# A change to a kernel

A Trainium2 kernel in Tile for eight cores. Each change is traced through the code before it is run; then its result is given, and at the end why.

## The inputs

From the reference program:

~~~python
D_MODEL = 1024
BATCH = 1
SEQ = 512
DEPTH = 2
HEAD_DIM = 64
A_HEADS = 8
A_KV_HEADS = 2
B_GROUPS = ((128, 1), (512, 4), (2048, 16))
B_HEADS_PER_GROUP = 4
B_HEADS = len(B_GROUPS) * B_HEADS_PER_GROUP
GRID_W = 64
ROPE_THETA = 10000.0
Q_BLOCK = 128
N_EXPERTS = 16
N_GROUPS = 4
EXPERTS_PER_GROUP = N_EXPERTS // N_GROUPS
TOP_K = 2
D_EXPERT = 256
LN_EPS = 1e-5
RMS_EPS = 1e-6
DN_ALPHA = (2.0 * DEPTH) ** 0.25
DN_BETA = (8.0 * DEPTH) ** -0.25
A_Q = A_HEADS * HEAD_DIM
A_KV = A_KV_HEADS * HEAD_DIM
B_W = B_HEADS * HEAD_DIM
B_OUT = B_HEADS_PER_GROUP * HEAD_DIM
N_IN = A_Q + 2 * A_KV + 3 * B_W + 2 * D_MODEL
IN_SPLITS = (A_Q, A_Q + A_KV, A_Q + 2 * A_KV, A_Q + 2 * A_KV + B_W,
             A_Q + 2 * A_KV + 2 * B_W, A_Q + 2 * A_KV + 3 * B_W)
kernel_name = "hybrid_gqa_dilated_moe_encoder"
_drawn_inputs = setup_float32
def setup_float32(seed: int = 0) -> dict:
    key = jax.random.key(0)
    ks = jax.random.split(key, 24)
    f32 = jnp.float32
    n = lambda k, shape, sc: jax.random.normal(k, shape, f32) * sc
    d = D_MODEL
    return {
        "x": n(ks[0], (BATCH, SEQ, d), 1.0),
        "c": n(ks[1], (BATCH, d), 1.0),
        "w_ada": n(ks[2], (DEPTH, d, 6 * d), 0.5 * d ** -0.5),
        "b_ada": n(ks[3], (DEPTH, 6 * d), 0.02),
        "w_in": n(ks[4], (DEPTH, d, N_IN), d ** -0.5),
        "q_norm_g": 1.0 + n(ks[5], (DEPTH, HEAD_DIM), 0.02),
        "k_norm_g": 1.0 + n(ks[6], (DEPTH, HEAD_DIM), 0.02),
        "w_branch_a": n(ks[7], (DEPTH, A_Q, d), A_Q ** -0.5),
        "w_branch_b": n(ks[8], (DEPTH, B_OUT, d), B_OUT ** -0.5),
        "w_out": n(ks[9], (DEPTH, d, d), DN_BETA * d ** -0.5),
        "ln1_g": 1.0 + n(ks[10], (DEPTH, d), 0.02),
        "ln1_b": n(ks[11], (DEPTH, d), 0.02),
        "w_router": n(ks[12], (d, N_EXPERTS), d ** -0.5),
        "router_bias": n(ks[13], (N_EXPERTS,), 0.01),
        "w_exp_gate": n(ks[14], (DEPTH, N_EXPERTS, d, D_EXPERT), d ** -0.5),
        "w_exp_up": n(ks[15], (DEPTH, N_EXPERTS, d, D_EXPERT), d ** -0.5),
        "w_exp_down": n(ks[16], (DEPTH, N_EXPERTS, D_EXPERT, d), DN_BETA * D_EXPERT ** -0.5),
        "ln2_g": 1.0 + n(ks[17], (DEPTH, d), 0.02),
        "ln2_b": n(ks[18], (DEPTH, d), 0.02),
    }
def setup_float32(seed=0):
    import zlib
    import numpy as np
    out = dict(_drawn_inputs(seed))
    spreads = {}
    factors = {'b_ada': 4.042, 'q_norm_g': 25.739, 'k_norm_g': 25.245, 'router_bias': 3.338}
    for name, (base, spread) in spreads.items():
        noise = np.random.default_rng([zlib.crc32(name.encode()), seed]).standard_normal(out[name].shape)
        drawn = base * np.exp(spread * noise) if base else spread * noise
        out[name] = __import__('jax').numpy.asarray(drawn.astype(out[name].dtype))
    for name, factor in factors.items():
        out[name] = (out[name] * factor).astype(out[name].dtype)
    return out
def setup_inputs():
    return {k: jnp.asarray(v).astype(jnp.bfloat16) for k, v in setup_float32(0).items()}
~~~

## The kernel

This version passes the check below. Parts that the changes do not touch are left out, as marked.

~~~python
import numpy as np
import ml_dtypes
import concourse.bass as bass
from concourse import mybir
BF = mybir.dt.bfloat16
F32 = mybir.dt.float32
ALU = mybir.AluOpType
ACTF = mybir.ActivationFunctionType
AX = mybir.AxisListType
G = [list(range(8))]
ALPHA = float((2.0 * 2) ** 0.25)
LN_EPS = 1e-5
# ... lines 13 to 15 left out
def _consts():
    bf = ml_dtypes.bfloat16
    ident = np.eye(128, dtype=np.float32).astype(bf)
    r = np.arange(4)[None, :]
    m = np.arange(128)[:, None]
    t = 4 * m + r
    row = (t // 64).astype(np.float32)
    col = (t % 64).astype(np.float32)
    inv = (10000.0 ** (-np.arange(0, 32, 2, dtype=np.float32) / 32)).astype(np.float32)
    ang = np.concatenate([row[..., None] * inv, col[..., None] * inv], -1)
    cos = np.repeat(np.cos(ang), 2, axis=-1)
    sin = np.repeat(np.sin(ang), 2, axis=-1)
    sgn = np.tile(np.array([-1.0, 1.0], np.float32), 32)
    sin = sin * sgn
    rope = np.stack([cos, sin], 1)
    rope = rope.astype(np.float32)
    BIG = 1e30
    dtab = np.zeros((2, 128, 2, 768), np.float32)
    mm = np.arange(128)
    for h in range(2):
        for rho in range(2):
            cl = 2 * h + rho
            tq = 4 * mm + cl
            tk0 = np.concatenate([4 * mm + rr for rr in range(4)])
            off = np.abs(tq[:, None] - tk0[None, :])
            dtab[h, :, rho, 0:512] = np.where(off <= 64, off, BIG)
            off = np.abs(tq[:, None] - tq[None, :])
            dtab[h, :, rho, 512:640] = np.where(off <= 256, off, BIG)
            dtab[h, :, rho, 640:768] = np.where(off % 16 == 0, off, BIG)
    dtab = dtab.astype(bf)
    slopes = 2.0 ** (-8.0 * np.arange(1, 13, dtype=np.float64) / 12)
    sl = np.zeros((8, 128, 3), np.float32)
    for c in range(8):
        for g in range(3):
            sl[c, :, g] = -slopes[g * 4 + c % 4]
    sel = np.zeros((8, 16, 256), np.float32)
    for c in range(8):
# ... lines 53 to 63 stand in the diff
    sl_d = nc.inline_tensor(sl_np, name="c_slopes")
    sel_d = nc.inline_tensor(sel_np, name="c_sel")
    pid = nc.sync.partition_id()
    pidv = nc.vector.partition_id()
    V, S, P_, T, SY = nc.vector, nc.scalar, nc.gpsimd, nc.tensor, nc.sync
    import contextlib
    with contextlib.ExitStack() as es:
        cp = es.enter_context(tc.sbuf_pool(name="const", bufs=1))
        wp = es.enter_context(tc.sbuf_pool(name="w", bufs=1))
        ap = es.enter_context(tc.sbuf_pool(name="act", bufs=1))
        pp = es.enter_context(tc.psum_pool(name="ps", bufs=1))
        def psA(dt=F32, shape=(128, 512)):
            return pp.tile(list(shape), dt, tag="psA", bufs=4, name="psA")
        def psB(dt=F32, shape=(128, 512)):
            return pp.tile(list(shape), dt, tag="psB", bufs=4, name="psB")
        DEP = mybir.DependencyInfo(mybir.DependencyClass.Sync, mybir.DependencyReason.DATA)
        def after(dmas, inst):
            for x in dmas:
                tc.add_manual_dep(x.ins, inst.ins.name, DEP, reason="load order")
        vec0 = cp.tile([104, 128], BF, name="vec0")
        vec1 = cp.tile([64, 128], BF, name="vec1")
        ident = cp.tile([128, 128], BF, name="ident")
        S.dma_start(out=vec0[0:8, :], in_=ins["c"][0].rearrange("(k p) -> k p", p=128))
        S.dma_start(out=ident[:], in_=ident_d[:, :])
        S.dma_start(out=vec0[8:104, :], in_=ins["b_ada"][:, :].rearrange("l (k p) -> (l k) p", p=128))
        wa0 = ap.tile([128, 8, 256], BF, tag="actt", bufs=1, name="wa0")
        w_ada = ins["w_ada"]
        SY.dma_start(out=wa0[:], in_=w_ada[0][:, bass.ds(pid * 256, 256)].rearrange("(k p) n -> p k n", p=128))
        xo = ap.tile([64, 1024], BF, tag="xo", bufs=1, name="xo")
        SY.dma_start(out=xo[:], in_=ins["x"][0].rearrange("(h i r) d -> h r i d", h=2, r=4)
                     [bass.ds(pid % 2, 1), bass.ds(pid // 2, 1)].rearrange("a b i d -> (a b i) d"))
        gqk = cp.tile([128, 2, 2, 64], BF, name="gqk")
        def small_loads():
            r = []
# ... lines 98 to 104 stand in the diff
        W = [dict(), dict()]
        def qkv_tiles(l):
            d = W[l]
            d["tok"] = wp.tile([128, 8, 384], BF, tag="wtok", bufs=1, name="wtok")
            d["ft"] = wp.tile([128, 8, 384], BF, tag="wft", bufs=1, name="wft")
        def load_slices(l, which, cols):
            src = w_in[l].rearrange("(k p) n -> p k n", p=128)
            r = []
            for o, c in cols:
                r.append(SY.dma_start(out=W[l][which][:, :, o:o + 64], in_=src[:, :, bass.ds(c, 64)]))
# ... lines 115 to 123 left out
        def load_gate(l):
# ... lines 125 to 127 left out
            return [SY.dma_start(out=d["gt"][:, :, 128 * i:128 * i + 128], in_=src[:, :, bass.ds(pid * 128 + (3072 + 1024 * i), 128)])
                    for i in range(2)]
        def load_out(l):
            d = W[l]
            d["pa"] = wp.tile([128, 4, 1024], BF, tag="wpa", bufs=1, name="wpa")
            d["pb"] = wp.tile([128, 4, 1024], BF, tag="wpb", bufs=1, name="wpb")
            d["wo"] = wp.tile([128, 8, 1024], BF, tag="wo", bufs=1, name="wo")
            r = [SY.dma_start(out=d["pa"][:], in_=ins["w_branch_a"][l].rearrange("(p q) n -> p q n", q=4))]
            for h in range(2):
                r.append(SY.dma_start(out=d["pb"][64 * h:64 * h + 64], in_=ins["w_branch_b"][l].rearrange("(p q) n -> p q n", q=4)))
            wsrc = ins["w_out"][l].rearrange("(k p) n -> p k n", p=128)
            for h in range(4):
                r.append(SY.dma_start(out=d["wo"][:, 2 * h:2 * h + 2], in_=wsrc[:, 2 * h:2 * h + 2]))
            return r
        def load_moe(l):
# ... lines 143 to 146 left out
            r = []
            for e in range(2):
                for nm, key in (("w_exp_gate", "wg"), ("w_exp_up", "wu")):
                    r.append(SY.dma_start(out=d[key][:, e], in_=ins[nm][l][bass.ds(pid * 2 + e, 1)].rearrange("a (k p) n -> p (a k) n", p=128)))
            for e in range(2):
                r.append(SY.dma_start(out=d["wd"][:, e], in_=ins["w_exp_down"][l][bass.ds(pid * 2 + e, 1)].rearrange("a (k p) n -> p (a k) n", p=128)))
# ... lines 153 to 159 stand in the diff
        sel = cp.tile([16, 256], BF, name="sel")
        SY.dma_start(out=rope[:], in_=rope_d[:, :, :, :])
        load_ft(0)
        late = load_tok(0)
        late.append(SY.dma_start(out=slp[:], in_=sl_d[:, :, :][bass.ds(pid, 1)].rearrange("a p n -> p (a n)")))
        late.append(SY.dma_start(out=dtab[:], in_=dtab_d[:, :, :, :][bass.ds(pid // 4, 1)].rearrange("a p r n -> p (a r) n")))
        late += load_v(0)
        late += load_gate(0)
        wa1 = wp.tile([128, 8, 512], BF, tag="wg", bufs=1, name="wa1")
# ... lines 169 to 174 stand in the diff
        V.memset(onesm[:], 1.0 / 1024)
        mhalf = cp.tile([128, 64], F32, name="mhalf")
        P_.memset(mhalf[:], -0.5)
        ct = cp.tile([8, 128], F32, name="ct")
        cth = cp.tile([8, 128], F32, name="cth")
        tanh_c = S.activation(cth[:], vec0[0:8, :], ACTF.Tanh, scale=0.5)
        after(small_loads(), tanh_c)
        V.scalar_tensor_tensor(ct[:], cth[:], 1.0, vec0[0:8, :], op0=ALU.add, op1=ALU.mult)
        V.tensor_scalar(vec0[0:8, :], ct[:], 0.5, None, op0=ALU.mult)
        pv0 = psB(BF, (128, 104))
        T.transpose(pv0[:], vec0[:], ident[0:104, 0:104])
        vT0 = cp.tile([128, 104], BF, name="vT0")
        V.tensor_copy(vT0[:], pv0[:])
        mod = cp.tile([128, 2, 48], F32, name="mod")
        def mod_part(wt, ncol, dst, bias, name):
            pm = psB(F32, (128, ncol))
            for c in range(ncol):
                for k in range(8):
                    T.matmul(pm[:, c:c + 1], lhsT=wt[:, k, c * 128:(c + 1) * 128], rhs=vT0[:, k:k + 1], start=(k == 0), stop=(k == 7))
            ms = cp.tile([128, ncol], F32, name="ms" + name)
            V.tensor_copy(ms[:], pm[:])
            mr = cp.tile([128, 8, ncol], F32, name="mr" + name)
            with tc.collective(replica_groups=G, shared_outs=[mr[:]], sems=1) as cc:
                inc = cc.remote_dma_broadcast_einops(mr[:], ms[:], remote_sem=cc.sems[0], repeat="R p f -> S p R f")
                cc.wait_inc(cc.sems[0], inc, acquire=[mr[:]])
            V.tensor_tensor(dst, mr[:].rearrange("p r n -> p (r n)"), bias, op=ALU.add)
        mod_part(wa0, 2, mod[:, 0, 0:16], vT0[:, 8:24], "a")
        sc1p = cp.tile([128, 2, 2, 8], F32, name="sc1p")
        V.tensor_scalar(sc1p[:, 0, 0, :], mod[:, 0, 8:16], 1.0, None, op0=ALU.add)
        bst = cp.tile([64, 2, 6], F32, name="bst")
        for i in range(2):
            V.bn_stats(bst[:, i, :], xo[:, 512 * i:512 * i + 512])
        bag = cp.tile([64, 4], F32, name="bag")
        V.bn_aggr(bag[:, 0:2], bst[:])
        P_.tensor_scalar(bag[:, 2:3], bag[:, 1:2], LN_EPS, None, op0=ALU.add)
        P_.tensor_tensor(bag[:, 3:4], bag[:, 2:3], mhalf[0:64, 0:1], op=ALU.pow)
        xn = ap.tile([64, 1024], BF, tag="Sb", bufs=2, name="xn")
        xni = V.tensor_scalar(xn[:], xo[:], bag[:, 0:1], bag[:, 3:4], op0=ALU.subtract, op1=ALU.mult)
# ... lines 213 to 244 stand in the diff
            r = []
            for i in range(2):
                gv = gqk[:, l, i, :]
                r.append(eng.tensor_tensor(ropel[:, l, 0, :, i, :], rope[:, 0, :, :], gv.unsqueeze(1).to_broadcast([128, 4, 64]), op=ALU.mult))
                for par in range(2):
                    r.append(eng.tensor_tensor(ropel[:, l, 1, :, i, par::2], rope[:, 1, :, par::2],
                                      gv[:, 1 - par::2].unsqueeze(1).to_broadcast([128, 4, 32]), op=ALU.mult))
            after(r, hin)
        def make_bias():
            for g, (a, b) in enumerate(((0, 512), (512, 640), (640, 768))):
# ... lines 255 to 279 stand in the diff
                make_rope(V, 0)
                make_bias()
# ... lines 282 to 288 stand in the diff
            hw = ap.tile([128, 8, 256], BF, tag="hw", bufs=1, name="hw")
            V.tensor_copy(hw[:], hTf[:, :, bass.ds((pidv // 4) * 256, 256)])
            tok, ft = d["tok"], d["ft"]
            q0 = ap.tile([64, 256], BF, tag="q0", bufs=1, name="q0")
            q1 = ap.tile([64, 256], BF, tag="q1", bufs=1, name="q1")
            q2 = ap.tile([64, 256], BF, tag="q2", bufs=1, name="q2")
# ... lines 295 to 302 left out
            def tok_mm(hf):
                pA = psA(F32, (128, 2, 256))
                for i in range(2):
                    r = 2 * hf + i
                    for k in range(8):
                        T.matmul(pA[:, i, :], lhsT=hTf[:, k, r * 128:(r + 1) * 128], rhs=tok[:, k, 0:256], start=(k == 0), stop=(k == 7))
                return pA
            def rope_half(hf, pA):
                sq = ap.tile([128, 2, 128], F32, tag="sq", bufs=2, name="sq")
                S.activation(sq[:], pA[:, :, 0:128], ACTF.Square)
                S.activation(vtok[:, 2 * hf:2 * hf + 2, :], pA[:, :, 128:256], ACTF.Copy)
                ss = ap.tile([128, 4], F32, tag="ss", bufs=2, name="ss")
                V.reduce_sum(ss[:], sq[:].rearrange("p i (q e) -> p (i q) e", e=64), axis=AX.X)
                rs = ap.tile([128, 4], F32, tag="rs", bufs=2, name="rs")
                P_.tensor_scalar(ss[:], ss[:], 64 * RMS_EPS, None, op0=ALU.add)
                P_.tensor_tensor(rs[:], ss[:], mhalf[:, 0:4], op=ALU.pow)
# ... lines 319 to 322 left out
                V.tensor_tensor(t1[:], pA[:, :, 0:128], C, op=ALU.mult)
# ... lines 324 to 343 left out
            def exp_(src, w, nm, n):
                Pm = ap.tile([128, 768], BF, tag="Pm", bufs=3, name="Pm")
                sm = ap.tile([128, 2], F32, tag="smx", bufs=4, name="smx")
# ... lines 347 to 351 left out
            def b_soft(i, s):
                Sb = ap.tile([128, 768], F32, tag="Sb", bufs=2, name="Sb")
# ... lines 354 to 362 left out
            def a_soft(sc):
                nm = ap.tile([128, 1], F32, tag="nm", bufs=4, name="nm")
                V.tensor_reduce(nm[:], sc[:], axis=AX.X, op=ALU.max, negate=True)
                return exp_(sc[:], 512, nm[:], 512)
            def trans(Pd, nblk, act):
                Pm, dg = Pd
                pt = ap.tile([128, 6, 128], BF, tag="pt", bufs=3, name="pt")
# ... lines 370 to 386 left out
            p3 = psA()
            for k in range(8):
                T.matmul(p3[:], lhsT=ft[:, k, 256:384], rhs=hTf[:, k, :], start=(k == 0), stop=(k == 7))
            S.activation(k0[:], p3[0:64, :], ACTF.Copy)
            V.tensor_copy(k1[:], p3[64:128, bass.ds((pidv // 4) * 256, 256)])
            p1 = psA(F32, (128, 256))
            for k in range(8):
                T.matmul(p1[:], lhsT=ft[:, k, 0:128], rhs=hw[:, k, :], start=(k == 0), stop=(k == 7))
            S.activation(q0[:], p1[0:64, :], ACTF.Copy, scale=0.125)
            V.tensor_scalar(q1[:], p1[64:128, :], 0.125, None, op0=ALU.mult)
            p2 = psA(F32, (128, 256))
            for k in range(8):
                T.matmul(p2[:], lhsT=ft[:, k, 128:256], rhs=hw[:, k, :], start=(k == 0), stop=(k == 7))
            S.activation(q2[:], p2[0:64, :], ACTF.Copy, scale=0.125)
# ... lines 401 to 409 left out
            pV = psA(F32, (128, 2, 128))
            for i in range(2):
                for k in range(8):
                    T.matmul(pV[:, i, :], lhsT=hw[:, k, i * 128:(i + 1) * 128], rhs=tok[:, k, 256:384], start=(k == 0), stop=(k == 7))
            S.activation(v12[:], pV[:], ACTF.Copy)
            gate(0)
            if l == 0:
                pv1 = psB(BF, (128, 64))
                T.transpose(pv1[:], vec1[:], ident[0:64, 0:64])
                lnv = cp.tile([128, 4, 2, 8], F32, name="lnv")
# ... lines 420 to 425 stand in the diff
                T.transpose(pT[:, r * 128:(r + 1) * 128], qk_sb[:, r, :], ident[:])
            qT = ap.tile([64, 512], BF, tag="qT", bufs=1, name="qT")
            kT = ap.tile([64, 512], BF, tag="kT", bufs=1, name="kT")
            S.activation(kT[:], pT[64:128, :], ACTF.Copy)
            V.tensor_copy(qT[:], pT[0:64, :])
            ptB1 = trans(PB1, 6, True)
            oB = psA(F32, (128, 256))
# ... lines 433 to 438 left out
            with tc.collective(replica_groups=G, shared_outs=[gr[:]], sems=1) as cc:
                inc = cc.remote_dma_broadcast_einops(gr[:].rearrange("p r i t -> p r (i t)"), gs[:].rearrange("p r i t -> p r (i t)"),
                                                     remote_sem=cc.sems[0], rearrange="R p S f -> S p R f")
                cc.wait_inc(cc.sems[0], inc, acquire=[gr[:]])
            oA = psA(F32, (64, 512))
            pts = []
            for r in range(4):
                if r < 3:
                    PA.append(a_soft(sc[r + 1]))
                pts.append(trans(PA[r], 4, r % 2 == 0))
                if r < 2:
                    sc.append(a_scores(r + 2))
# ... lines 451 to 453 left out
            snd = S.activation(sendT[0:64, :], oA[:], ACTF.Copy)
# ... lines 455 to 457 left out
            with tc.collective(replica_groups=G, shared_outs=[rA[:], rB[:]], sems=2) as cc:
                incA = cc.remote_dma_broadcast_einops(rA[:], sendT[0:64, :], remote_sem=cc.sems[0],
                                                      rearrange="R (i q) (S t) -> S (R i) q t", sizes={"q": 4, "t": 64})
                incB = cc.remote_dma_broadcast_einops(rB[:], sendT[64:128, :], remote_sem=cc.sems[1],
                                                      rearrange="R (i q) (S t) -> S (R i) q t", sizes={"q": 4, "t": 64})
                cc.wait_inc(cc.sems[0], incA, acquire=[rA[:]])
                cc.wait_inc(cc.sems[1], incB, acquire=[rB[:]])
            after(load_moe(l), snd)
            pa = psA(F32, (128, 8, 64))
            pb = psA(F32, (128, 8, 64))
            for dst, w, src in ((pa, d["pa"], rA), (pb, d["pb"], rB)):
# ... lines 469 to 507 stand in the diff
                       for i in range(2)]
                qkv_tiles(1)
                nxt += load_ft(1) + load_tok(1) + load_v(1) + load_gate(1)
                after(nxt, hin2)
            hlo = ap.tile([128, 8, 64], BF, tag="hlo", bufs=1, name="hlo")
            P_.tensor_tensor(hlo[:], h2[:], hhi[:], op=ALU.subtract)
            plg = psB(F32, (64, 16))
            for n, hh in enumerate((hhi, hlo)):
                for k in range(8):
                    T.matmul(plg[:], lhsT=hh[:, k, :], rhs=wr[:, k, :], start=(n == 0 and k == 0), stop=(n == 1 and k == 7))
            rt = ap.tile([64, 12, 16], F32, tag="rt", bufs=1, name="rt")
            sco, selv = rt[:, 0, :], rt[:, 1, :]
            S.activation(rt[:, 2, :], plg[:], ACTF.Exp, scale=-1.0)
            V.tensor_scalar(rt[:, 2, :], rt[:, 2, :], 1.0, None, op0=ALU.add)
            V.reciprocal(sco, rt[:, 2, :])
            V.tensor_tensor(selv, sco, rb[:], op=ALU.add)
# ... lines 524 to 533 left out
            V.tensor_tensor(gr_, t1_, t2_, op=ALU.add)
            gm = rt[:, 5, 0:1]
            V.reduce_max(gm, gr_, axis=AX.X)
# ... lines 537 to 539 left out
            V.tensor_tensor(w4, s4, t2_.unsqueeze(2).to_broadcast([64, 4, 4]), op=ALU.is_ge)
            V.tensor_tensor(w4, w4, ig.unsqueeze(2).to_broadcast([64, 4, 4]), op=ALU.mult)
            V.tensor_tensor(rt[:, 7, :], rt[:, 6, :], sco, op=ALU.mult)
            dn = rt[:, 5, 8:9]
            V.reduce_sum(dn, rt[:, 7, :], axis=AX.X)
            V.reciprocal(rt[:, 5, 9:10], dn)
            cmb = ap.tile([64, 16], BF, tag="cmb", bufs=1, name="cmb")
            V.tensor_scalar(cmb[:], rt[:, 7, :], rt[:, 5, 9:10], None, op0=ALU.mult)
            pct = psB(BF, (16, 64))
            T.transpose(pct[:], cmb[:], ident[0:64, 0:64])
# ... lines 550 to 552 left out
            with tc.collective(replica_groups=G, shared_outs=[ctr[:]], sems=1) as cc:
                inc = cc.remote_dma_broadcast_einops(ctr[:], cts[:], remote_sem=cc.sems[0], repeat="R p t -> S p R t")
                cc.wait_inc(cc.sems[0], inc, acquire=[ctr[:]])
            h2f = h2T[:].rearrange("p k r t -> p k (r t)")
# ... lines 557 to 559 left out
            for e in range(2):
                for f in range(2):
                    pg, pu = psA(), psA()
                    for dst, w in ((pg, d["wg"]), (pu, d["wu"])):
                        for k in range(8):
                            T.matmul(dst[:], lhsT=w[:, e, k, f * 128:(f + 1) * 128], rhs=h2f[:, k, :], start=(k == 0), stop=(k == 7))
                    th = ap.tile([128, 512], F32, tag="tg", bufs=2, name="tg")
                    S.activation(th[:], pg[:], ACTF.Tanh, scale=0.5)
                    sl = ap.tile([128, 512], F32, tag="sl", bufs=2, name="sl")
                    V.scalar_tensor_tensor(sl[:], th[:], 1.0, pg[:], op0=ALU.add, op1=ALU.mult)
                    V.scalar_tensor_tensor(act[:, e, f, :], sl[:], 0.5, pu[:], op0=ALU.mult, op1=ALU.mult)
                pcb = psB()
                T.matmul(pcb[:], lhsT=sel[:, e * 128:(e + 1) * 128], rhs=ctr[:].rearrange("p r t -> p (r t)"), start=True, stop=True)
                S.activation(cb[:, e, :], pcb[:], ACTF.Copy)
                for f in range(2):
                    V.tensor_tensor(act[:, e, f, :], act[:, e, f, :], cb[:, e, :], op=ALU.mult)
            if l == 0:
# ... lines 577 to 588 stand in the diff
                    pyv = py[:].rearrange("p (s t) -> p s t", t=64)
                    if dd % 2 == 0:
                        S.activation(ys[:, :, dd, :], pyv, ACTF.Copy)
                    else:
                        V.tensor_copy(ys[:, :, dd, :], pyv)
                with tc.collective(replica_groups=G, shared_outs=[yr[:]], sems=1) as cc:
# ... lines 595 to 609 stand in the diff
        og = ap.tile([64, 1024], BF, tag="xo", bufs=1, name="og")
        V.tensor_copy(og[:], po[:].rearrange("p k d -> p (k d)"))
        oall = wp.tile([64, 8, 1024], BF, tag="wo", bufs=1, name="oall")
        with tc.collective(replica_groups=G, shared_outs=[oall[:]], sems=1) as cc:
            inc = cc.remote_dma_broadcast_einops(oall[:], og[:], remote_sem=cc.sems[0], repeat="R p f -> S p R f")
            cc.wait_inc(cc.sems[0], inc, acquire=[oall[:]])
        ov = out[0].rearrange("(h i r) d -> h r i d", h=2, r=4)
        for R in range(8):
            SY.dma_start(out=ov[R % 2, R // 2], in_=oall[:, R, :])
~~~

## The check

Each version is built for the chip and then run in the instruction-level simulator with its race detector on. The run must end, and the outputs must be finite and agree with the reference within bounds. A version can fail by a data race, a semaphore race, a deadlock, NaN or inf, wrong values, a read of memory that it has not written, or a refusal by the build. The simulator fills memory that was never written with NaN and refuses most reads of bytes that still belong to an earlier tile. Tile gives a tile its slot at its first write; tiles of one tag take their slots in the order in which the code first writes them, while other ready work may be reordered; a deadlock over slots is found when the kernel is built. The race detector takes semaphore waits and drains, with what follows from them, as order. Queue order serves between TensorE's matmuls and transposes, except in the row-tile case below; on another engine it does not order a compute instruction's write after an earlier compute instruction's read, whatever the distance. It also counts as data races, when nothing orders them, two engines on one PSUM bank and 32-partition quadrant, reads included; two matmuls from different row tiles of one tiling mode into one bank and quadrant; and two Pool instructions in which different Q7 cores both read or both write the same 16 partitions, the cores being counted from each operand's start partition. A wait on an engine's compute instruction covers its earlier compute instructions. Most reads of SBUF or PSUM bytes last written under another tensor's name are refused, padding included.

## Change 1, to the kernel above

~~~diff
--- before.py
+++ after.py
@@ -53,11 +53,14 @@
         for e in range(2):
             sel[c, 2 * c + e, e * 128:(e + 1) * 128] = 1.0
     sel = sel.astype(bf)
-    return ident, rope, dtab, sl, sel
+    eye4 = np.concatenate([np.eye(4, dtype=np.float32), -np.eye(4, dtype=np.float32)], 1)
+    return ident, rope, dtab, sl, sel, np.eye(128, dtype=np.float32), eye4
 def kernel(tc, ins, outs):
     nc = tc.nc
     out = outs[0]
-    ident_np, rope_np, dtab_np, sl_np, sel_np = _consts()
+    ident_np, rope_np, dtab_np, sl_np, sel_np, identf_np, eye4_np = _consts()
+    identf_d = nc.inline_tensor(identf_np, name="c_identf")
+    eye4_d = nc.inline_tensor(eye4_np, name="c_eye4")
     ident_d = nc.inline_tensor(ident_np, name="c_ident")
     rope_d = nc.inline_tensor(rope_np, name="c_rope")
     dtab_d = nc.inline_tensor(dtab_np, name="c_dtab")
@@ -98,7 +101,7 @@
             for l in range(2):
                 for i, nm in enumerate(["q_norm_g", "k_norm_g"]):
                     r.append(S.dma_start(out=gqk[:, l, i, :], in_=ins[nm][l].unsqueeze(0).to_broadcast([128, 64])))
-            for i, nm in enumerate(["ln1_g", "ln1_b", "ln2_g", "ln2_b"]):
+            for i, nm in enumerate(["ln1_g", "ln2_g", "ln1_b", "ln2_b"]):
                 r.append(S.dma_start(out=vec1[16 * i:16 * i + 16, :], in_=ins[nm][:, :].rearrange("l (k p) -> (l k) p", p=128)))
             return r
         w_in = ins["w_in"]
@@ -153,7 +156,7 @@
             return r
         qkv_tiles(0)
         rope = ap.tile([128, 2, 4, 64], F32, tag="ys", bufs=2, name="rope")
-        dtab = ap.tile([128, 2, 768], BF, tag="yr", bufs=2, name="dtab")
+        dtab = ap.tile([128, 2, 768], BF, tag="Sb", bufs=2, name="dtab")
         slp = cp.tile([128, 3], F32, name="slp")
         wr = cp.tile([128, 8, 16], BF, name="wr")
         rb = cp.tile([64, 16], BF, name="rb")
@@ -169,6 +172,10 @@
         late.append(SY.dma_start(out=wa1[:], in_=w_ada[0][:, bass.ds(pid * 512 + 2048, 512)].rearrange("(k p) n -> p k n", p=128)))
         late += load_out(0)
         late.append(SY.dma_start(out=sel[:], in_=sel_d[:, :, :][bass.ds(pid, 1)].rearrange("a p n -> p (a n)")))
+        identf = cp.tile([128, 128], F32, name="identf")
+        eye4 = cp.tile([4, 8], F32, name="eye4")
+        late.append(SY.dma_start(out=identf[:], in_=identf_d[:, :]))
+        late.append(SY.dma_start(out=eye4[:], in_=eye4_d[:, :]))
         late.append(SY.dma_start(out=wr[:], in_=ins["w_router"][:, :].rearrange("(k p) n -> p k n", p=128)))
         late.append(SY.dma_start(out=rb[:], in_=ins["router_bias"][:].unsqueeze(0).to_broadcast([64, 16])))
         onesm = cp.tile([128, 128], BF, name="onesm")
@@ -213,32 +220,145 @@
         pxn, pxm = psA(BF, (128, 5, 64)), psA(BF, (128, 3, 64))
         for k in range(8):
             T.transpose(pxn[:, k, :] if k < 5 else pxm[:, k - 5, :], xn[:, k * 128:(k + 1) * 128], ident[0:64, 0:64])
-        xT = ap.tile([128, 8, 64], F32, tag="xT", bufs=2, name="xT")
+        xT = ap.tile([128, 8, 64], F32, tag="xT", bufs=1, name="xT")
         def bk(v):
             return v.unsqueeze(2).to_broadcast([128, 8, 64])
         def bt(v):
             return v.unsqueeze(1).to_broadcast([128, 8, 64])
-        def layer_norm(t, dst):
+        NS = {}
+        def ln_setup():
+            lv = lnv[:].rearrange("p (c w) l k -> p c (w l) k", c=2)
+            g, b = lv[:, 0], lv[:, 1]
+            pr = cp.tile([128, 2, 4, 8], BF, name="pr")
+            V.tensor_copy(pr[:, 0], b)
+            V.tensor_copy(pr[:, 1], g)
+            p0 = psB(F32, (128, 64))
+            T.matmul(p0[:], lhsT=onesm[:], rhs=pr[:].rearrange("p a n k -> p (a n k)"), start=True, stop=True)
+            scl = cp.tile([128, 5, 4], F32, name="scl")
+            V.reduce_sum(scl[:, 0:2, :].rearrange("p a n -> p (a n)"), p0[:].rearrange("p (a k) -> p a k", k=8), axis=AX.X)
+            bc = cp.tile([128, 4, 8], F32, name="bc")
+            V.tensor_tensor(bc[:], b, scl[:, 0, :].unsqueeze(2).to_broadcast([128, 4, 8]), op=ALU.subtract)
+            pq = cp.tile([128, 3, 4, 8], BF, name="pq")
+            V.tensor_tensor(pq[:, 0], g, g, op=ALU.mult)
+            V.tensor_tensor(pq[:, 1], g, bc[:], op=ALU.mult)
+            V.tensor_tensor(pq[:, 2], bc[:], bc[:], op=ALU.mult)
+            p1 = psB(F32, (128, 96))
+            T.matmul(p1[:], lhsT=onesm[:], rhs=pq[:].rearrange("p a n k -> p (a n k)"), start=True, stop=True)
+            V.reduce_sum(scl[:, 2:5, :].rearrange("p a n -> p (a n)"), p1[:].rearrange("p (a k) -> p a k", k=8), axis=AX.X)
+            nsc = cp.tile([128, 5, 4], F32, name="nsc")
+            V.tensor_scalar(nsc[:], scl[:], -1.0, None, op0=ALU.mult)
+            svs = cp.tile([128, 3, 4, 8], BF, name="svs")
+            V.tensor_scalar(svs[:, 0], pr[:, 1], 1.0 / 1024, None, op0=ALU.mult)
+            V.tensor_scalar(svs[:, 1:3], pq[:, 0:2], 1.0 / 1024, None, op0=ALU.mult)
+            ag = cp.tile([128, 2, 4, 8], F32, name="ag")
+            V.tensor_scalar(ag[:, 0], g, ALPHA, None, op0=ALU.mult)
+            V.tensor_scalar(ag[:, 1], b, ALPHA, None, op0=ALU.mult)
+            NS.update(scl=scl, nsc=nsc, svs=svs, ag=ag, g=g, b=b, bc=bc)
+        def ln_consts(which, l, lm, wm):
+            n = 2 * which + l
+            o = 0 if wm == 0 else 24
+            Sv, sh = sc1p[:, lm, wm, :], mod[:, lm, o:o + 8]
+            V4 = cp.tile([128, 8, 4], F32, name="V4_%d" % n)
+            P_.tensor_tensor(V4[:, :, 0], NS["g"][:, n], Sv, op=ALU.mult)
+            P_.tensor_tensor(V4[:, :, 1], NS["bc"][:, n], Sv, op=ALU.mult)
+            P_.tensor_copy(V4[:, :, 2], Sv)
+            P_.tensor_copy(V4[:, :, 3], sh)
+            rc = ap.tile([4, 8, 128], F32, tag="rc", bufs=2, name="rc")
+            for h in range(2):
+                pt = psB(F32, (4, 4, 128))
+                for k in range(4):
+                    T.matmul(pt[:, k, :], lhsT=V4[:, 4 * h + k, :], rhs=identf[:], start=True, stop=True)
+                S.activation(rc[:, 4 * h:4 * h + 4, :], pt[:], ACTF.Copy)
+            return V4, rc
+        def ln_chain(emit_pair, xa, gvec, which, l, cst):
+            n = 2 * which + l
+            t = ap.tile([128, 8, 64], F32, tag="Sb", bufs=2, name="tt")
             st = ap.tile([128, 8, 2, 64], BF, tag="st", bufs=1, name="st")
-            S.activation(st[:, :, 0, :], t[:], ACTF.Copy)
-            S.activation(st[:, :, 1, :], t[:], ACTF.Square)
-            ps = psB(F32, (128, 128))
+            ps = [psB(F32, (128, 128)) for _ in range(4 if cst else 1)]
+            if cst:
+                tG = ap.tile([128, 8, 64], F32, tag="tG", bufs=1, name="tG")
+            def stats(j):
+                for k in (2 * j, 2 * j + 1):
+                    st_, sp_ = (k == 0), (k == 7)
+                    T.matmul(ps[0][:], lhsT=onesm[:], rhs=st[:, k].rearrange("p a t -> p (a t)"), start=st_, stop=sp_)
+                    if cst:
+                        sv = NS["svs"]
+                        T.matmul(ps[1][:], lhsT=sv[:, 1, n, k:k + 1].to_broadcast([128, 128]), rhs=st[:, k].rearrange("p a t -> p (a t)"), start=st_, stop=sp_)
+                        T.matmul(ps[2][:, 0:64], lhsT=sv[:, 0, n, k:k + 1].to_broadcast([128, 128]), rhs=st[:, k, 0, :], start=st_, stop=sp_)
+                        T.matmul(ps[3][:, 0:64], lhsT=sv[:, 2, n, k:k + 1].to_broadcast([128, 128]), rhs=st[:, k, 0, :], start=st_, stop=sp_)
+            for j in range(4):
+                px = emit_pair(j)
+                sl2 = slice(2 * j, 2 * j + 2)
+                for i in range(2):
+                    k = 2 * j + i
+                    V.scalar_tensor_tensor(t[:, k, :], px[:, i, :], gvec[:, k:k + 1], xa[:, k, :], op0=ALU.mult, op1=ALU.add)
+                V.tensor_copy(st[:, sl2, 0, :], t[:, sl2, :])
+                S.activation(st[:, sl2, 1, :], t[:, sl2, :], ACTF.Square)
+                if cst:
+                    P_.tensor_tensor(tG[:, sl2, :], t[:, sl2, :], cst[0][:, sl2, 0].unsqueeze(2).to_broadcast([128, 2, 64]), op=ALU.mult)
+                if j >= 1:
+                    stats(j - 1)
+            stats(3)
+            sm = ap.tile([128, 16, 64], F32, tag="sm", bufs=1, name="sm")
+            mu, msq, var, sd, r = (sm[:, i, :] for i in range(5))
+            V.tensor_copy(mu, ps[0][:, 0:64])
+            V.tensor_tensor(msq, mu, mu, op=ALU.mult)
+            V.tensor_tensor(var, ps[0][:, 64:128], msq, op=ALU.subtract)
+            V.tensor_scalar(var, var, 0.0, LN_EPS, op0=ALU.max, op1=ALU.add)
+            S.activation(sd, var, ACTF.Sqrt)
+            if not cst:
+                V.reciprocal(r, sd)
+                return t, mu, r
+            A, u0, u2, C2, C1, w1, m2, v2, r2, Rr, mr = (sm[:, i, :] for i in range(5, 16))
+            scl, nsc = NS["scl"], NS["nsc"]
+            V.scalar_tensor_tensor(A, mu, nsc[:, 1, n:n + 1], ps[2][:, 0:64], op0=ALU.mult, op1=ALU.add)
+            V.tensor_scalar(u0, mu, scl[:, 2, n:n + 1], None, op0=ALU.mult)
+            V.scalar_tensor_tensor(u0, ps[1][:, 0:64], 2.0, u0, op0=ALU.mult, op1=ALU.subtract)
+            V.tensor_tensor(u2, u0, mu, op=ALU.mult)
+            V.tensor_tensor(C2, ps[1][:, 64:128], u2, op=ALU.subtract)
+            V.scalar_tensor_tensor(C1, mu, nsc[:, 3, n:n + 1], ps[3][:, 0:64], op0=ALU.mult, op1=ALU.add)
+            V.reciprocal(r, sd)
+            V.tensor_tensor(m2, A, r, op=ALU.mult)
+            V.tensor_tensor(w1, C2, r, op=ALU.mult)
+            V.scalar_tensor_tensor(w1, C1, 2.0, w1, op0=ALU.mult, op1=ALU.add)
+            V.tensor_tensor(w1, w1, r, op=ALU.mult)
+            V.tensor_tensor(v2, m2, m2, op=ALU.mult)
+            V.scalar_tensor_tensor(v2, w1, scl[:, 4, n:n + 1], v2, op0=ALU.add, op1=ALU.subtract)
+            V.tensor_scalar(v2, v2, 0.0, LN_EPS, op0=ALU.max, op1=ALU.add)
+            S.activation(v2, v2, ACTF.Sqrt)
+            q = ap.tile([4, 4, 64], F32, tag="q4", bufs=1, name="q4")
+            P_.tensor_tensor(q[:, 0, :], mu[0:4], r[0:4], op=ALU.mult)
+            P_.tensor_scalar(q[:, 1, :], m2[0:4], eye4[:, 6:7], eye4[:, 1:2], op0=ALU.mult, op1=ALU.add)
+            P_.tensor_scalar(q[:, 0, :], q[:, 0, :], eye4[:, 4:5], None, op0=ALU.mult)
+            P_.tensor_tensor(q[:, 1, :], q[:, 0, :], q[:, 1, :], op=ALU.add)
+            V.reciprocal(r2, v2)
+            V.tensor_tensor(Rr, r, r2, op=ALU.mult)
+            V.tensor_tensor(q[:, 2, :], q[:, 1, :], r2[0:4], op=ALU.mult)
+            V.tensor_scalar(q[:, 2, :], q[:, 2, :], eye4[:, 3:4], None, op0=ALU.add)
+            pc = [psA(F32, (128, 4, 64)) for _ in range(2)]
             for k in range(8):
-                T.matmul(ps[:], lhsT=onesm[:], rhs=st[:, k].rearrange("p a t -> p (a t)"), start=(k == 0), stop=(k == 7))
-            sm = ap.tile([128, 4, 64], F32, tag="sm", bufs=2, name="sm")
-            V.tensor_copy(sm[:, 0, :], ps[:, 0:64])
-            V.tensor_tensor(sm[:, 1, :], sm[:, 0, :], sm[:, 0, :], op=ALU.mult)
-            V.tensor_tensor(sm[:, 2, :], ps[:, 64:128], sm[:, 1, :], op=ALU.subtract)
-            V.tensor_scalar(sm[:, 2, :], sm[:, 2, :], 0.0, LN_EPS, op0=ALU.max, op1=ALU.add)
-            S.activation(sm[:, 2, :], sm[:, 2, :], ACTF.Sqrt)
-            V.reciprocal(sm[:, 3, :], sm[:, 2, :])
-            V.tensor_tensor(dst[:], t[:], bt(sm[:, 0, :]), op=ALU.subtract)
-            V.tensor_tensor(dst[:], dst[:], bt(sm[:, 3, :]), op=ALU.mult)
-        def modulate(n, l, which, h):
-            tmp = ap.tile([128, 8, 64], F32, tag="tmpa", bufs=1, name="tmpa")
-            V.tensor_tensor(tmp[:], n[:], bk(sc1p[:, l, which, :]), op=ALU.mult)
-            o = 0 if which == 0 else 24
-            return V.tensor_tensor(h, tmp[:], bk(mod[:, l, o:o + 8]), op=ALU.add)
+                T.matmul(pc[k // 4][:, k % 4, :], lhsT=cst[1][:, k, :], rhs=q[:, 2, :], start=True, stop=True)
+            zR = ap.tile([128, 8, 64], F32, tag="Sb", bufs=2, name="zR")
+            hhi = ap.tile([128, 8, 64], BF, tag="hs", bufs=2, name="hs")
+            bt_ = lambda v, m: v.unsqueeze(1).to_broadcast([128, m, 64])
+            V.tensor_tensor(zR[:, 0:5, :], tG[:, 0:5, :], bt_(Rr, 5), op=ALU.mult)
+            P_.tensor_tensor(zR[:, 5:8, :], tG[:, 5:8, :], bt_(Rr, 3), op=ALU.mult)
+            V.tensor_tensor(hhi[:, 0:4, :], zR[:, 0:4, :], pc[0][:], op=ALU.add)
+            hin = V.tensor_tensor(hhi[:, 4:8, :], zR[:, 4:8, :], pc[1][:], op=ALU.add)
+            xn = ap.tile([128, 8, 64], F32, tag="xT", bufs=1, name="xT")
+            P_.tensor_tensor(xn[:], t[:], bt(mu), op=ALU.subtract)
+            P_.tensor_tensor(xn[:], xn[:], bt(r), op=ALU.mult)
+            P_.tensor_tensor(xn[:], xn[:], bk(NS["ag"][:, 0, n]), op=ALU.mult)
+            P_.tensor_tensor(xn[:], xn[:], bk(NS["ag"][:, 1, n]), op=ALU.add)
+            return hhi, zR, pc, hin, xn
+        def gather_h(hhi):
+            dst = ap.tile([128, 8, 8, 64], BF, tag="hT", bufs=1, name="hT")
+            with tc.collective(replica_groups=G, shared_outs=[dst[:]], sems=2) as cc:
+                inc = [cc.remote_dma_broadcast_einops(dst[:, 4 * i:4 * i + 4], hhi[:, 4 * i:4 * i + 4], remote_sem=cc.sems[i], repeat="R p k t -> S p k R t")
+                       for i in range(2)]
+                for i in range(2):
+                    cc.wait_inc(cc.sems[i], inc[i], acquire=[dst[:, 4 * i:4 * i + 4]])
+            return dst
         bias = cp.tile([128, 2, 768], F32, name="bias")
         ropel = cp.tile([128, 2, 2, 4, 2, 64], F32, name="ropel")
         def make_rope(eng, l):
@@ -255,25 +375,21 @@
                 S.activation(bias[:, :, a:b], dtab[:, :, a:b], ACTF.Copy, scale=slp[:, g:g + 1])
         sendT = ap.tile([128, 512], BF, name="sendT")
         V.memset(sendT[:], 0.0)
+        CST = {}
         for l in range(2):
             d = W[l]
-            hown_t = ap.tile([128, 8, 64], BF, tag="hs", bufs=2, name="hs")
             if l == 0:
+                hown_t = ap.tile([128, 8, 64], BF, tag="hs", bufs=2, name="hs")
                 for k in range(5, 8):
                     S.activation(hown_t[:, k, :], pxm[:, k - 5, :], ACTF.Identity, scale=sc1p[:, 0, 0, k:k + 1], bias=mod[:, 0, k:k + 1])
-                hm = ap.tile([128, 8, 64], F32, tag="tmpa", bufs=1, name="hm")
+                hm = ap.tile([128, 8, 64], F32, tag="Sb", bufs=2, name="hm")
                 V.tensor_tensor(hm[:, 0:5, :], pxn[:], sc1p[:, 0, 0, 0:5].unsqueeze(2).to_broadcast([128, 5, 64]), op=ALU.mult)
                 hin = V.tensor_tensor(hown_t[:, 0:5, :], hm[:, 0:5, :], mod[:, 0, 0:5].unsqueeze(2).to_broadcast([128, 5, 64]), op=ALU.add)
                 after(late, hin)
+                hT = gather_h(hown_t)
             else:
-                n0 = ap.tile([128, 8, 64], F32, tag="n0", bufs=2, name="n0")
-                layer_norm(xT, n0)
-                hin = modulate(n0, l, 0, hown_t[:])
-                after(load_out(1), hin)
-            hT = ap.tile([128, 8, 8, 64], BF, tag="hT", bufs=1, name="hT")
-            with tc.collective(replica_groups=G, shared_outs=[hT[:]], sems=1) as cc:
-                inc = cc.remote_dma_broadcast_einops(hT[:], hown_t[:], remote_sem=cc.sems[0], repeat="R p k t -> S p k R t")
-                cc.wait_inc(cc.sems[0], inc, acquire=[hT[:]])
+                hT = gather_h(hnext)
+                after(load_out(1), hnin)
             if l == 0:
                 gi = V.tensor_scalar(gqk[:, :, 1, :], gqk[:, :, 1, :], 8.0, None, op0=ALU.mult)
                 after([gi], hin)
@@ -282,7 +398,7 @@
                 px = psB(BF, (128, 8, 64))
                 for k in range(8):
                     T.transpose(px[:, k, :], xo[:, k * 128:(k + 1) * 128], ident[0:64, 0:64])
-                xti = V.tensor_copy(xT[:], px[:])
+                xti = V.tensor_scalar(xT[:], px[:], ALPHA, None, op0=ALU.mult)
                 after([xti], hin)
                 make_rope(P_, 1)
             hTf = hT[:].rearrange("p k r t -> p k (r t)")
@@ -420,6 +536,8 @@
                 V.tensor_copy(lnv[:], pv1[:].rearrange("p (a l k) -> p a l k", a=4, l=2))
                 mod_part(wa1, 4, mod[:, 0, 16:48], vT0[:, 24:56], "b")
                 V.tensor_scalar(sc1p[:, 0, 1, :], mod[:, 0, 32:40], 1.0, None, op0=ALU.add)
+                ln_setup()
+                CST[(0, 0)] = ln_consts(0, 0, 0, 1)
             ptB0 = trans(PB0, 6, False)
             pT = psA(BF, (128, 512))
             for r in range(4):
@@ -469,39 +587,24 @@
                 for dt in range(8):
                     for q in range(4):
                         T.matmul(dst[:, dt, :], lhsT=w[:, q, dt * 128:(dt + 1) * 128], rhs=src[:, q, :], start=(q == 0), stop=(q == 3))
-            m1 = ap.tile([128, 8, 64], F32, tag="tmpa", bufs=1, name="m1")
-            m2 = ap.tile([128, 8, 64], F32, tag="tmpt", bufs=1, name="m2")
+            m1 = ap.tile([128, 8, 64], F32, tag="Sb", bufs=2, name="m1")
+            m2 = ap.tile([128, 8, 64], F32, tag="tG", bufs=1, name="m2")
             mT = ap.tile([128, 8, 64], BF, tag="mT", bufs=1, name="mT")
             V.tensor_tensor(m1[:], pa[:], gr[:, :, 0, :], op=ALU.mult)
             V.tensor_tensor(m2[:], pb[:], gr[:, :, 1, :], op=ALU.mult)
             V.tensor_tensor(mT[:], m1[:], m2[:], op=ALU.add)
-            px = psA(F32, (128, 8, 64))
-            for dt in range(8):
-                for k in range(8):
-                    T.matmul(px[:, dt, :], lhsT=d["wo"][:, k, dt * 128:(dt + 1) * 128], rhs=mT[:, k, :], start=(k == 0), stop=(k == 7))
-            def residual_ln(px, x_old, goff, which):
-                tmp = ap.tile([128, 8, 64], F32, tag="tmpa", bufs=1, name="tmpa")
-                V.tensor_tensor(tmp[:], px[:], bk(mod[:, l, goff:goff + 8]), op=ALU.mult)
-                t = ap.tile([128, 8, 64], F32, tag="tmpt", bufs=1, name="tmpt")
-                V.scalar_tensor_tensor(t[:].rearrange("p k t -> p (k t)"), x_old[:].rearrange("p k t -> p (k t)"), ALPHA,
-                                       tmp[:].rearrange("p k t -> p (k t)"), op0=ALU.mult, op1=ALU.add)
-                n = ap.tile([128, 8, 64], F32, tag="n0", bufs=2, name="n0")
-                layer_norm(t, n)
-                x_new = ap.tile([128, 8, 64], F32, tag="xT", bufs=2, name="xT")
-                V.tensor_tensor(n[:], n[:], bk(lnv[:, 2 * which, l, :]), op=ALU.mult)
-                V.tensor_tensor(x_new[:], n[:], bk(lnv[:, 2 * which + 1, l, :]), op=ALU.add)
-                return x_new
-            x1 = residual_ln(px, xT, 16, 0)
-            n1 = ap.tile([128, 8, 64], F32, tag="n0", bufs=2, name="n0")
-            layer_norm(x1, n1)
-            h2 = ap.tile([128, 8, 64], F32, tag="h2", bufs=1, name="h2")
-            modulate(n1, l, 1, h2[:])
-            hhi = ap.tile([128, 8, 64], BF, tag="hs", bufs=2, name="hs")
-            hin2 = V.tensor_copy(hhi[:], h2[:])
-            h2T = ap.tile([128, 8, 8, 64], BF, tag="hT", bufs=1, name="h2T")
-            with tc.collective(replica_groups=G, shared_outs=[h2T[:]], sems=1) as cc:
-                inc = cc.remote_dma_broadcast_einops(h2T[:], hhi[:], remote_sem=cc.sems[0], repeat="R p k t -> S p k R t")
-                cc.wait_inc(cc.sems[0], inc, acquire=[h2T[:]])
+            def wout_pair(j):
+                px = psA(F32, (128, 2, 64))
+                for i in range(2):
+                    dt = 2 * j + i
+                    for k in range(8):
+                        T.matmul(px[:, i, :], lhsT=d["wo"][:, k, dt * 128:(dt + 1) * 128], rhs=mT[:, k, :], start=(k == 0), stop=(k == 7))
+                return px
+            hhi, zR, pc, hin2, xT = ln_chain(wout_pair, xT, mod[:, l, 16:24], 0, l, CST[(0, l)])
+            h2T = gather_h(hhi)
+            h2 = ap.tile([128, 8, 64], F32, tag="tG", bufs=1, name="h2")
+            for i in range(2):
+                V.tensor_tensor(h2[:, 4 * i:4 * i + 4], zR[:, 4 * i:4 * i + 4], pc[i][:], op=ALU.add)
             if l == 0:
                 wa2 = wp.tile([128, 8, 768], BF, name="wa2")
                 nxt = [SY.dma_start(out=wa2[:, :, 384 * i:384 * i + 384], in_=w_ada[1][:, bass.ds(pid * 768 + 384 * i, 384)].rearrange("(k p) n -> p k n", p=128))
@@ -577,12 +680,14 @@
                 mod_part(wa2, 6, mod[:, 1, :], vT0[:, 56:104], "c")
                 V.tensor_scalar(sc1p[:, 1, 0, :], mod[:, 1, 8:16], 1.0, None, op0=ALU.add)
                 V.tensor_scalar(sc1p[:, 1, 1, :], mod[:, 1, 32:40], 1.0, None, op0=ALU.add)
-            pff = psB()
-            for c in range(2):
-                ys = ap.tile([128, 8, 4, 64], BF, tag="ys", bufs=2, name="ys")
-                yr = ap.tile([128, 8, 4, 64], BF, tag="yr", bufs=2, name="yr")
-                for dd in range(4):
-                    dt = c * 4 + dd
+                CST[(1, 0)] = ln_consts(1, 0, 1, 0)
+                CST[(0, 1)] = ln_consts(0, 1, 1, 1)
+            yrs = []
+            for c in range(4):
+                ys = ap.tile([128, 8, 2, 64], BF, tag="ys", bufs=2, name="ys")
+                yr = ap.tile([128, 8, 2, 64], BF, tag="yr", bufs=4, name="yr")
+                for dd in range(2):
+                    dt = c * 2 + dd
                     py = psA()
                     for ef in range(4):
                         T.matmul(py[:], lhsT=d["wd"][:, ef // 2, ef % 2, dt * 128:(dt + 1) * 128], rhs=act[:, ef // 2, ef % 2, :], start=(ef == 0), stop=(ef == 3))
@@ -595,15 +700,25 @@
                     inc = cc.remote_dma_broadcast_einops(yr[:].rearrange("p s d t -> p s (d t)"), ys[:].rearrange("p s d t -> p s (d t)"),
                                                          remote_sem=cc.sems[0], rearrange="R p S f -> S p R f")
                     cc.wait_inc(cc.sems[0], inc, acquire=[yr[:]])
+                yrs.append(yr)
+            def ysum_pair(j):
+                pf = psA(F32, (128, 2, 64))
                 for R in range(8):
-                    T.matmul(pff[:, c * 256:(c + 1) * 256], lhsT=ident[:], rhs=yr[:, R].rearrange("p d t -> p (d t)"), start=(R == 0), stop=(R == 7))
-            pffv = pff[:].rearrange("p (k t) -> p k t", t=64)
-            class _V:
-                def __init__(self, a): self.a = a
-                def __getitem__(self, i): return self.a
-            xT = residual_ln(_V(pffv), x1, 40, 1)
+                    T.matmul(pf[:].rearrange("p d t -> p (d t)"), lhsT=ident[:], rhs=yrs[j][:, R].rearrange("p d t -> p (d t)"), start=(R == 0), stop=(R == 7))
+                return pf
+            if l == 0:
+                hnext, _, _, hnin, xT = ln_chain(ysum_pair, xT, mod[:, 0, 40:48], 1, 0, CST[(1, 0)])
+            else:
+                t, mu, r = ln_chain(ysum_pair, xT, mod[:, 1, 40:48], 1, 1, None)
         xb = ap.tile([128, 8, 64], BF, tag="hs", bufs=2, name="hs")
-        V.tensor_copy(xb[:], xT[:])
+        zf = ap.tile([128, 8, 64], F32, tag="Sb", bufs=2, name="zf")
+        for eng, a, b in ((V, 0, 5), (P_, 5, 8)):
+            m = b - a
+            gk, bk_ = (v[:, 3, a:b].unsqueeze(2).to_broadcast([128, m, 64]) for v in (NS["g"], NS["b"]))
+            eng.tensor_tensor(zf[:, a:b], t[:, a:b], mu.unsqueeze(1).to_broadcast([128, m, 64]), op=ALU.subtract)
+            eng.tensor_tensor(zf[:, a:b], zf[:, a:b], gk, op=ALU.mult)
+            eng.tensor_tensor(zf[:, a:b], zf[:, a:b], r.unsqueeze(1).to_broadcast([128, m, 64]), op=ALU.mult)
+            eng.tensor_tensor(xb[:, a:b], zf[:, a:b], bk_, op=ALU.add)
         po = psA(BF, (64, 8, 128))
         for k in range(8):
             T.transpose(po[:, k, :], xb[:, k, :], ident[:])
~~~

### Trace

1. The hunks in order.
 - `_consts` returns two more arrays, an fp32 identity and `eye4` (4 x 8). Both become inline tensors.
 - `small_loads` reorders the `vec1` rows to ln1_g, ln2_g, ln1_b, ln2_b.
 - `dtab` moves from tag "yr" (bufs=2) to tag "Sb" (bufs=2).
 - `identf` and `eye4` tiles are loaded, and their DMAs join `late`.
 - `xT` goes to bufs=1. `layer_norm` and `modulate` are replaced by `ln_setup`, `ln_consts`, `ln_chain` and `gather_h`. These use psB tiles (up to four at once), two psA tiles `pc`, and tags Sb, tG, st, sm, rc, q4, hs, xT, hT.
 - In the loop, `hm` moves to "Sb", and the gather uses two semaphores, one per k half.
 - `xti` scales by ALPHA. `ln_setup` and the first `ln_consts` follow `mod_part` "b".
 - `m1` goes to "Sb" and `m2` to "tG". Output projection and residual become `wout_pair` plus `ln_chain`.
 - The expert exchange becomes four rounds with "yr" at bufs=4, and `ysum_pair` sums in psA.
 - The final normalization is split between Vector and Pool.

2. vec1 order. `lnv` is [128, 4, 2, 8] with a = 0..3. `"p (c w) l k -> p c (w l) k"` with c=2 makes c=0 the two gains and c=1 the two biases, and n = 2*which + l. The last use, `v[:, 3, a:b]`, is ln2 at layer 1. This closes.

3. Normalization algebra. The scl rows are mean b, mean g, mean g², mean g·bc and mean bc². `svs` rows 0, 1, 2 are g, g², g·bc over 1024, and `stats` uses indices 1, 0, 2 for `ps[1]`, `ps[2]`, `ps[3]`. A = mean(tg) - mu·mean(g), so m2 = A·r. With `eye4` columns 4, 6, 1 and 3, the rows of q become -mu·r·r2, r2, -m2·r2 and 1. They pair with gS, bcS, S and sh of `V4`. Adding tG·r·r2, with tG = t·gS, gives the modulated second normalization. The residual is kept pre-multiplied by ALPHA: `xti` uses ALPHA and `ag` carries ALPHA. The values agree.

4. PSUM. Do the four `ps` groups disturb one another through cleared written-bits? The Trainium skill's PSUM page says a first matmul clears the bits of its whole bank over the quadrants it writes. Two live tiles sit in different banks, and each of `ps[0]` to `ps[3]` holds one accumulation group. `wout_pair` and `ysum_pair` use psA, and `pc` takes two of its four slots after the px tiles have been read. In `pc` and `pt` every matmul is a complete group, so no partial sum is cleared. Each Pool operand of the chain lies in SBUF. No fault here.

5. The rings of the new chain.
 - "Sb" within a layer: `m1`, `t`, `zR`. `zR` takes the slot of `m1`, which was freed when mT was made. The next `t` waits for the Pool reads that build `xn`.
 - "tG": `m2`, `tG`, `h2` with one slot. `h2` waits for the reads of `tG` by `zR`, which do not need `h2`.
 - "rc": three tiles, two slots. The third waits for the `pc` matmuls of layer 0's first chain, which precede it.
 - "xT" with one slot: the new `xn` waits for the last read of the old one by `t`.
 - "yr" with four slots holds all of `yrs`; layer 1's tiles wait for `ysum_pair` of layer 0.
 - "hs": the third tile waits for the `hown_t` gather.
 These close.

6. The start of the kernel and tag "Sb". The first writes of Sb tiles, in code order:
 - `late.append(SY.dma_start(out=dtab[:], ...))`, among the early loads;
 - `xni = V.tensor_scalar(xn[:], xo[:], ...)`, with `xn` in `tag="Sb", bufs=2`;
 - `V.tensor_tensor(hm[:, 0:5, :], pxn[:], ...)`, with `hm` now also in "Sb".
 Sizes are 3072, 2048 and 2048 bytes per partition. A slot holds the largest, so size raises no issue.
 Two slots for three tiles: `dtab` one, `xn` the other, and `hm` the slot of `xn` once the transposes have read it. By count alone this would run.

7. When can the `dtab` DMA be issued? `after(late, hin)` runs `tc.add_manual_dep(x.ins, inst.ins.name, DEP, ...)` for each DMA in `late`. Which way does the edge point? The helper's name and `reason="load order"` say the loads follow the instruction. `after([xti], hin)` and `after(load_moe(l), snd)` likewise pass operations to be held behind an earlier one. So the `dtab` DMA, though written earlier in the code, waits for `hin`.

8. What does `hin` need? `hin = V.tensor_tensor(hown_t[:, 0:5, :], hm[:, 0:5, :], ...)` reads `hm`. `hm` reads `pxn`, the output of `T.transpose(pxn[:, k, :] ..., xn[:, k * 128:(k + 1) * 128], ...)` for k = 0 to 4. Those read `xn`. So the chain is `xn` write, transposes, `hm`, `hin`, `dtab` DMA.

9. What does the write of `xn` need? Besides `xo` and `bag`, it needs an Sb slot. Tiles of one tag are first written in the code's order, so the first write of `xn` comes behind that of `dtab`. The second slot being free does not help, since `xn` is not next in the order. This closes a cycle: `dtab` DMA waits for `hin`, `hin` for `hm`, `hm` for `xn`, and `xn` for its turn behind `dtab`. `hm`, third in the tag, is behind `dtab` too.

10. Was this cycle there before the change? `dtab` was in "yr", whose other tiles are the later `yr` receives, far after `hin`. "Sb" then began with `xn`, and `hm` was in "tmpa". So the old form had no edge from `dtab` to `xn`; the new tag alone adds it. Could `rope` in "ys" do the same? Its DMA is not in `late`, so it is free to go. Other members of `late` (`wtok`, gate and out weights, `wa1` in "wg", constants) share no tag with anything that `hin` needs: `wa0` is in "actt" and `vT0` and `mod` are constants. The new `identf` and `eye4` are likewise constants of their own, first read after the first gather.

11. Remaining places. The two-semaphore gather waits for each half separately with its own count. `after(load_out(1), hnin)` holds the weight loads behind an instruction of the previous layer, which needs none of them. In the final split, Vector covers k 0..4 and Pool k 5..7 of `zf` and `xb`, on disjoint bytes. No earlier failure is seen.

12. Weighing. The arithmetic, the banks and the later rings hold. The slot order in "Sb" against the manual edge on the `dtab` load is a cycle on every schedule, and it is met while slots are being allocated, before any run. The forecast is a deadlock found at build; the remaining doubt is whether the builder applies the tag order to a load whose manual edge comes from a later instruction.

Verdict before the run: it deadlocks (chance of passing: 8 in 100).

### Result

The version deadlocked.

~~~text
concourse.bass_interp.DeadlockException: Deadlock detected!
Core 0, ins I-136, InstDMACopy from kernel.py::117 deadlocked waiting for instruction I-246, InstTensorTensor from kernel.py::387 to complete in instruction I-136
Core 0, ins I-137, InstDMACopy from kernel.py::117 deadlocked waiting for instruction I-246, InstTensorTensor from kernel.py::387 to complete in instruction I-137
Core 0, ins I-137, InstDMACopy from kernel.py::117 deadlocked waiting for instruction I-136, InstDMACopy from kernel.py::117 to start in instruction I-137
Core 0, ins I-138, InstDMACopy from kernel.py::117 deadlocked waiting for instruction I-137, InstDMACopy from kernel.py::117 to start in instruction I-138
Core 0, ins I-140, InstDMACopy from kernel.py::167 deadlocked waiting for instruction I-246, InstTensorTensor from kernel.py::387 to complete in instruction I-140
Core 0, ins I-140, InstDMACopy from kernel.py::167 deadlocked waiting for instruction I-139, InstDMACopy from kernel.py::117 to start in instruction I-140
Core 0, ins I-141, InstDMACopy from kernel.py::168 deadlocked waiting for instruction I-246, InstTensorTensor from 
~~~

## Trying a fix

Steps 6 to 9 found this: I-246 at line 387 is `hin`, I-141 at line 168 is the `dtab` load (message cut there), and the others are sibling `late` loads. `dtab` needs a tag first used after `hin`; "rc" already has 4096-byte slots.

~~~diff
--- before.py
+++ after.py
@@ -157,5 +157,5 @@
         qkv_tiles(0)
         rope = ap.tile([128, 2, 4, 64], F32, tag="ys", bufs=2, name="rope")
-        dtab = ap.tile([128, 2, 768], BF, tag="Sb", bufs=2, name="dtab")
+        dtab = ap.tile([128, 2, 768], BF, tag="rc", bufs=2, name="dtab")
         slp = cp.tile([128, 3], F32, name="slp")
         wr = cp.tile([128, 8, 16], BF, name="wr")
~~~

"Sb" again begins with `xn` and `hm`, so `hin` no longer stands behind `dtab`. In "rc", `dtab` and the first constants take the two slots; the second constants reuse `dtab`'s after `make_bias`, and the third still wait for layer 0's first `pc`. No slot grows, since 3072 bytes fit in 4096. The risk left is a fault in the new normalization or exchange that the deadlock hid, such as a race or a refused broadcast operand. Chance of passing: 77 in 100.

The patched version passed the check.

The pass confirms that the ring is gone once the `dtab` load leaves "Sb"; the patched version was not run on a chip. The patch cures the fault for the check and takes back no part of the rewrite. It gives up only a little freedom: the first and second `rc` tiles now come behind `dtab`. The forecast's "again begins with `xn` and `hm`" is half false: before the change `hm` was in "tmpa". Its "needs a tag first used after `hin`" is stricter than the rule: the ring is also broken by a tag whose earlier tiles do not wait for `hin`, as long as nothing that `hin` needs comes after `dtab` in it.

## Why change 1 failed

The deciding rule is the one stated with the check: tiles of one tag are first written in code order, so a free second slot does not let `xn` or `hm` pass `dtab`. Before the change `dtab` was in "yr", whose other tiles come long after `hin`, and `hm` was in "tmpa", so "Sb" began with `xn`. The message prints the manual-edge half of the ring; the pass bears out the slot half.

On a chip. The build stops while the instructions are being ordered, so no program exists and nothing reaches a chip.

The trace in hindsight. Steps 6 to 9 decided it: the code order of "Sb", the direction of the `after` edge, and `hin` needing `hm` and `xn`. Recounted, the sizes in step 6 hold: 3072, 2048 and 2048 bytes.

Step 5 is false in "'Sb' within a layer: `m1`, `t`, `zR`". `b_soft` also writes an F32 [128, 768] tile of that tag, layer 0's second `ln_chain` adds another `t` and `zR`, and the last layer adds `t` and `zf`. The list for "tG" is short in the same way: layer 0's second `ln_chain` writes another `tG` after `h2`. Neither the deadlock nor the pass of the patched version turns on this.

Step 7 read the edge's direction from the helper's name, and the message confirms it. The doubt left open in step 12, whether the tag order binds a load held by a later instruction, is settled by the deadlock together with the pass of the patched version, which changes only the tag of `dtab`.

To carry over. When a tile whose load is held behind a later instruction by a manual edge moves to another tag, list that tag's first writes in code order and check that nothing the instruction needs comes after the load, even where a slot is free.
